# A change to a kernel

A Trainium2 kernel in Tile. Each change is traced through the code before it is run; then its result is given, and at the end why.

## The inputs

From the reference program:

~~~python
D_MODEL = 1024
BATCH = 1
SEQ = 256
DEPTH = 2
MIX_WIDTH = D_MODEL
GM_HEADS = 4
GM_WIDTH = MIX_WIDTH // 2
GM_HEAD_DIM = GM_WIDTH // GM_HEADS
GM_CHUNK = 128
GLA_HEADS = 4
GLA_WIDTH = MIX_WIDTH - GM_WIDTH
GLA_DV = GLA_WIDTH // GLA_HEADS
GLA_KEY_WIDTH = GLA_WIDTH // 2
GLA_DK = GLA_KEY_WIDTH // GLA_HEADS
GLA_GATE_RANK = 16
GLA_TAU = 16.0
GLA_CHUNK = 64
IN_COLS = 2 * GM_WIDTH + 2 * GLA_KEY_WIDTH + 2 * GLA_WIDTH + GLA_GATE_RANK
D_FF = 2816
N_EXPERTS = 8
TOP_K = 2
D_FF_EXPERT = 3584
N_DENSE = (DEPTH + 1) // 2
N_MOE = DEPTH // 2
LN_EPS = 1e-5
RMS_EPS = 1e-6
DEEPNORM_ALPHA = (2 * DEPTH) ** 0.25
DEEPNORM_BETA = (8 * DEPTH) ** -0.25
kernel_name = 'hybrid_gmlp_gla_deepnorm_moe'
_drawn_inputs = setup_inputs
def setup_inputs(seed: int = 0) -> dict:
    key = jax.random.key(seed)
    ks = jax.random.split(key, 22)
    nrm = jax.random.normal
    f32 = jnp.float32
    D = D_MODEL
    return {
        'x': nrm(ks[0], (BATCH, SEQ, D), f32),
        'w_in': nrm(ks[1], (DEPTH, D, IN_COLS), f32) * D ** -0.5,
        'gm_ws': nrm(ks[2], (DEPTH, GM_HEADS, GM_CHUNK, GM_CHUNK), f32) * GM_CHUNK ** -0.5,
        'gm_bs': 1.0 + 0.1 * nrm(ks[3], (DEPTH, GM_HEADS, GM_CHUNK), f32),
        'gm_ln_g': 1.0 + 0.1 * nrm(ks[4], (DEPTH, GM_WIDTH), f32),
        'gm_ln_b': 0.02 * nrm(ks[5], (DEPTH, GM_WIDTH), f32),
        'gla_wa2': nrm(ks[6], (DEPTH, GLA_GATE_RANK, GLA_KEY_WIDTH), f32) * GLA_GATE_RANK ** -0.5,
        'gla_ba': 0.1 * nrm(ks[7], (DEPTH, GLA_KEY_WIDTH), f32),
        'gla_norm_g': 1.0 + 0.1 * nrm(ks[8], (DEPTH, GLA_WIDTH), f32),
        'w_out': nrm(ks[9], (DEPTH, MIX_WIDTH, D), f32) * MIX_WIDTH ** -0.5 * DEEPNORM_BETA,
        'ln_mix_g': 1.0 + 0.1 * nrm(ks[10], (DEPTH, D), f32),
        'ln_mix_b': 0.02 * nrm(ks[11], (DEPTH, D), f32),
        'ffn_w_gate': nrm(ks[12], (N_DENSE, D, D_FF), f32) * D ** -0.5,
        'ffn_w_up': nrm(ks[13], (N_DENSE, D, D_FF), f32) * D ** -0.5,
        'ffn_w_down': nrm(ks[14], (N_DENSE, D_FF, D), f32) * D_FF ** -0.5 * DEEPNORM_BETA,
        'router_w': nrm(ks[15], (N_MOE, D, N_EXPERTS), f32) * D ** -0.5,
        'exp_w_gate': nrm(ks[16], (N_MOE, N_EXPERTS, D, D_FF_EXPERT), f32) * D ** -0.5,
        'exp_w_up': nrm(ks[17], (N_MOE, N_EXPERTS, D, D_FF_EXPERT), f32) * D ** -0.5,
        'exp_w_down': nrm(ks[18], (N_MOE, N_EXPERTS, D_FF_EXPERT, D), f32) * D_FF_EXPERT ** -0.5 * DEEPNORM_BETA,
        'ln_ffn_g': 1.0 + 0.1 * nrm(ks[19], (DEPTH, D), f32),
        'ln_ffn_b': 0.02 * nrm(ks[20], (DEPTH, D), f32),
    }
def setup_inputs(seed=0):
    import zlib
    import numpy as np
    out = dict(_drawn_inputs(seed))
    spreads = {}
    factors = {'gm_ln_b': 8.0, 'gla_ba': 5.099}
    for name, (base, spread) in spreads.items():
        noise = np.random.default_rng([zlib.crc32(name.encode()), seed]).standard_normal(out[name].shape)
        drawn = base * np.exp(spread * noise) if base else spread * noise
        out[name] = __import__('jax').numpy.asarray(drawn.astype(out[name].dtype))
    for name, factor in factors.items():
        out[name] = (out[name] * factor).astype(out[name].dtype)
    return out
~~~

## The kernel

This version passes the check below. Parts that the changes do not touch are left out, as marked.

~~~python
from contextlib import ExitStack
import concourse.bass as bass
import concourse.tile as tile
from concourse import mybir
from concourse.masks import make_identity
from concourse._compat import with_exitstack
F32 = mybir.dt.float32
F32R = mybir.dt.float32r
I32 = mybir.dt.int32
ET = mybir.EngineType
AF = mybir.ActivationFunctionType
ALU = mybir.AluOpType
AX = mybir.AxisListType
P = 128
D = 1024
KT = D // P
DEPTH = 2
H = 4
FF = 2816
FE = 3584
NE = 8
ALPHA = float((2 * DEPTH) ** 0.25)
LN_EPS = 1e-5
# ... lines 24 to 30 stand in the diff
HALF = 64
LEAD_E = 12
@with_exitstack
def trunk(ctx: ExitStack, tc: tile.TileContext, x, w_in, gm_ws, gm_bs, gm_ln_g, gm_ln_b, gla_wa2, gla_ba,
          gla_norm_g, w_out, ln_mix_g, ln_mix_b, ffn_g, ffn_u, ffn_d, router_w, exp_g, exp_u, exp_d,
          ln_ffn_g, ln_ffn_b, out):
    nc = tc.nc
    x = x[0]
    out = out[0]
    const = ctx.enter_context(tc.tile_pool(name="const", bufs=1))
    wt = ctx.enter_context(tc.tile_pool(name="wt", bufs=1))
    act = ctx.enter_context(tc.tile_pool(name="act", bufs=2))
    mix_only = ctx.enter_context(ExitStack())
    mix = mix_only.enter_context(tc.tile_pool(name="mix", bufs=1))
    ps_y = ctx.enter_context(tc.tile_pool(name="psy", bufs=4, space=bass.MemoryType.PSUM))
    ps_w = ctx.enter_context(tc.tile_pool(name="psw", bufs=4, space=bass.MemoryType.PSUM))
    def f4(name, dt=F32, shape=(P, D)):
        return act.tile(list(shape), dt, tag="f4", name=name, bufs=2)
    def s2(name, dt=F32, shape=(P, 512)):
        return act.tile(list(shape), dt, tag="s2", name=name, bufs=6)
    def s1(name, dt=F32, shape=(P, 256)):
        return mix.tile(list(shape), dt, tag="s1", name=name, bufs=7)
# ... lines 53 to 59 stand in the diff
        return ps_w.tile(list(shape), dt, tag="w", name=name)
    ctx.enter_context(tc.manual_schedule())
    xf = [f4(f"xin{tb}") for tb in range(2)]
    nc.sync.dma_start(xf[0], x[0:P, :])
    warm = const.tile([P, 1], F32, name="warm")
    nc.vector.memset(warm, 0.0)
    nc.scalar.activation(warm, warm, AF.Gelu)
    ident = const.tile([P, P], F32, name="ident")
    make_identity(nc, ident)
    tri = s2("tri")[:, 0:P]
    nc.gpsimd.memset(tri, 1.0 / TAU)
    nc.gpsimd.affine_select(tri, tri, pattern=[[1, P]], compare_op=ALU.is_ge, fill=0.0, base=0,
                            channel_multiplier=-1)
    nc.gpsimd.memset(tri[0:64, 64:128], 0.0)
    suf = s2("suf")[:, 0:P]
    nc.gpsimd.memset(suf, 1.0 / TAU)
    nc.gpsimd.affine_select(suf, suf, pattern=[[-1, P]], compare_op=ALU.is_ge, fill=0.0, base=-1,
                            channel_multiplier=1)
    nc.gpsimd.memset(suf[64:128, 0:64], 0.0)
    cmask = mix.tile([P, 2], F32, name="cmask")
# ... lines 80 to 82 left out
    tri_r = mix.tile([P, P], F32R, name="tri_r")
    nc.vector.tensor_copy(tri_r, tri)
    suf_r = mix.tile([P, P], F32R, name="suf_r")
    nc.vector.tensor_copy(suf_r, suf)
    cind_r = mix.tile([P, 2], F32R, name="cind_r")
# ... lines 88 to 93 left out
    for tb in range(2):
        t = mix.tile([P, 2, 2, P], F32, name=f"qbd{tb}")
        nc.gpsimd.memset(t, 0.0)
        qbd.append(t)
        t = mix.tile([P, H, P], F32, name=f"scT{tb}")
        nc.gpsimd.memset(t, 0.0)
        scT.append(t)
    idle = list(range(NS))
    room = [wt] * NS
    class Stream:
        def __init__(self):
            self.plan, self.index, self.parts, self.raw, self.held = [], {}, {}, {}, {}
# ... lines 106 to 111 left out
        def add(self, key, src, a, b, pieces=1, ticks=4, whole=False):
# ... lines 113 to 115 left out
            self.plan.append((src, a, b, pieces, self.at))
            self.at += ticks
        def cols(self, key, w, c0, n, pieces=(1, 1), ticks=None, whole=()):
            v = w[:, c0:c0 + n].rearrange("(k p) n -> p k n", p=P)
            kk = 2048 // n
            for u in range(KT // kk):
                self.add((*key, u), v[:, u * kk:u * kk + kk, :], kk, n, pieces[u] if kk > 2 else 1, ticks or kk,
                         u in whole)
        def rows(self, key, w, r0, ticks=4, pieces=1, order="(k p) n -> p k n"):
            self.add(key, w[r0:r0 + 256, :].rearrange(order, p=P), 2, D, pieces, ticks)
        def slot(self, name, dt, a, b):
            n = idle.pop(0)
            t = room[n].tile([P, 2048], dt, tag=f"w{n}", name=name)
            return t[:, 0:a * b].rearrange("p (a b) -> p a b", a=a), n
        def load(self):
            i = self.loaded
            src, a, b, pieces, _ = self.plan[i]
            self.raw[i] = r, _ = self.slot(f"r{i}", F32, a, b)
# ... lines 134 to 140 left out
        def converting(self):
# ... lines 142 to 145 left out
            r, slot = self.raw.pop(i)
            if i in self.whole:
                self.parts[i] = r, None
                self.held[i] = slot,
                self.split += 1
                return
            h, sh = self.slot(f"h{i}", F32R, a, b)
            l, sl = self.slot(f"l{i}", F32R, a, b)
# ... lines 154 to 157 left out
            idle.append(slot)
            self.parts[i] = h, l
            self.held[i] = sh, sl
            self.split += 1
        def pump(self, most=100, lead=None):
            lead = lead or self.lead
            while True:
                while self.loaded < len(self.plan) and (
                        len(idle) > 1 + max(0, self.freed + self.reserve - self.split)):
                    self.load()
                if not most or self.split >= min(self.cap, len(self.plan)) or len(idle) < 2:
# ... lines 169 to 178 left out
        def drop(self, key):
            i = self.index[key]
            if i not in self.whole:
                sh, sl = self.held[i]
                self.held[i] = sh,
                idle.append(sl)
        def free(self, key):
            assert self.index[key] == self.freed, (key, self.index[key], self.freed)
            self.parts.pop(self.freed)
            idle.extend(self.held.pop(self.freed))
            self.freed += 1
    W = Stream()
    class Task:
        def __init__(self, gen):
            self.gen, self.wait, self.over = gen, 0, False
            side.append(self)
            self.step()
        def step(self):
            try:
                self.wait = next(self.gen)
            except StopIteration:
                self.over = True
        def finish(self):
            while not self.over:
                self.step()
# ... lines 204 to 214 left out
    def mm3(ps, xh, xl, wh, wl, start, stop):
        nc.tensor.matmul(ps, xh, wh, start=start, stop=False)
        nc.tensor.matmul(ps, xh, wl, start=False, stop=False)
        nc.tensor.matmul(ps, xl, wh, start=False, stop=stop)
# ... lines 219 to 223 left out
    def load_gb(g, b, nm):
        r = []
        for v, n in ((g, "g"), (b, "b")):
            r.append([])
            for hf in range(2):
                t = s2(f"{n}{nm}{hf}")
                nc.gpsimd.dma_start(t, bcast(v[hf * 512:hf * 512 + 512], 512))
                r[-1].append(t)
        return r
    def rsqrt(dst, src, eps, n):
        nc.vector.tensor_scalar(dst, src, eps, None, op0=ALU.add)
        nc.gpsimd.tensor_tensor(dst, dst, mhalf[:, 0:n], op=ALU.pow)
    def norm(y, st, gt, bt, nm):
        mv = tiny(f"mv{nm}", 2)
        nc.vector.bn_aggr(mv, st)
        rs = tiny(f"rs{nm}", 1)
        rsqrt(rs, mv[:, 1:2], LN_EPS, 1)
        for hf in range(2):
# ... lines 242 to 250 stand in the diff
            for j in range(4):
                c = (hf * 4 + j) * P
                nc.tensor.transpose(tp[:, j, :], xf[tb][:, c:c + P], ident)
            split(xh[:, hf * 4:hf * 4 + 4, :], xl[:, hf * 4:hf * 4 + 4, :], tp)
            if hf == 0:
                yield 1
    def ln_T(py, tb, gb, nm, xT, lag, release):
        W.hold = True
        st = tiny(f"st{nm}{tb}", 12)
        for hf in range(2):
            s = slice(hf * 512, hf * 512 + 512)
            nc.vector.scalar_tensor_tensor(xf[tb][:, s], xf[tb][:, s], ALPHA, py[tb][hf], op0=ALU.mult, op1=ALU.add)
            nc.vector.bn_stats(st[:, hf * 6:hf * 6 + 6], xf[tb][:, s])
        norm(xf[tb], st, *gb, f"{nm}{tb}")
        if tb == 1:
            W.pump(1, 100)
# ... lines 267 to 271 left out
    def boundary(mm, py, gb, nm, xT, lead, release=True):
# ... lines 273 to 275 left out
        t0 = Task(ln_T(py, 0, gb, nm, xT, 9, False))
        mm(1)
        t0.finish()
        return Task(ln_T(py, 1, gb, nm, xT, 10, release))
    def products(keys, xT, n, nm, done, ready=None, paired=False):
        if paired:
            for i, key in enumerate(keys):
                ps = [psw(f"{nm}{i}{tb}") for tb in range(2)]
                for u in range(2):
                    wh, wl = W.get((*key, u))
                    for tb in range(2):
                        xh, xl = xT[tb]
                        for j in range(4):
                            k = 4 * u + j
                            mm3(ps[tb], xh[:, k, :], xl[:, k, :], wh[:, j, :], wl[:, j, :], k == 0, k == KT - 1)
# ... lines 291 to 293 left out
                    W.free((*key, u))
            return
        for tb in range(2):
            if tb == 1 and ready is not None:
                ready.finish()
            for i, key in enumerate(keys):
                p = psw(f"{nm}{i}{tb}")
                kk = 2048 // n
                for u in range(KT // kk):
                    wh, wl = W.get((*key, u))
                    xh, xl = xT[tb]
                    for j in range(kk):
                        k = u * kk + j
                        mm3(p[:, 0:n], xh[:, k, :], xl[:, k, :], wh[:, j, :], wl[:, j, :], k == 0, k == KT - 1)
                        tick()
                    if tb == 1:
                        W.free((*key, u))
                done(i, tb, p)
    def transposed_parts(sg, nm, kt):
# ... lines 313 to 320 stand in the diff
        wh, wl = W.get(key)
        for j in range(2):
            for hf in range(2):
                s = slice(hf * 512, hf * 512 + 512)
                mm3(py[hf], ck[:, j, :], cl[:, j, :], wh[:, j, s], wl[:, j, s], first and j == 0, last and j == 1)
            tick(2)
    was, wa2 = [], []
    def thin(ps, w2, xT_tb, n):
        xh, xl = xT_tb
        for k in range(KT):
            nc.tensor.matmul(ps, w2[:, k, :], xh[:, k, :], start=k == 0, stop=False)
            nc.tensor.matmul(ps[0:n, :], w2[:, k, 0:n], xl[:, k, :], start=False, stop=k == KT - 1)
    stage = mix.tile([P, P], F32, name="stage")
    nc.gpsimd.memset(stage, 0.0)
    cols = const.tile([P, H * DEPTH], F32, name="cols")
    def column_vectors():
        stp = psy("stp", (P, P))
        nc.tensor.transpose(stp, stage, ident)
        nc.vector.tensor_copy(cols, stp[:, 0:H * DEPTH])
    def bs_col(l, h):
        return cols[:, H * l + h:H * l + h + 1]
    def small_weights(l, queue, lag):
        t = s2(f"wa{l}", F32, (P, KT, 16))
        queue.dma_start(t, w_in[l, :, 2560:2576].rearrange("(k p) n -> p k n", p=P))
        t2 = mix.tile([33, 256], F32, tag="wa2", name=f"wa2_{l}")
# ... lines 346 to 348 left out
        w2 = mix.tile([P, KT, 32], F32R, tag="wa", name=f"wa{l}")
        yield lag
        split(w2[:, :, 0:16], w2[:, :, 16:32], t)
        was.append(w2)
        wa2.append(t2)
    rw = const.tile([P, KT, 2 * NE], F32R, name="rw")
    def router_weights():
        t = s2("rws", F32, (P, KT, NE))
        nc.gpsimd.dma_start(t, router_w[0].rearrange("(k p) n -> p k n", p=P))
        yield 40
        split(rw[:, :, 0:NE], rw[:, :, NE:2 * NE], t)
# ... lines 360 to 388 left out
    def mixer(l, xT, small, ready, nxT):
# ... lines 390 to 393 left out
        tasks = {}
        def gated(i, tb, p):
            if i == 0:
                tasks["gv", tb] = Task(gated_v(tb, p))
            else:
                tasks["gu", tb] = Task(gated_u(tb, p))
        def gated_v(tb, p):
            gv = s2(f"gv{l}{tb}")
            nc.scalar.activation(gv, p, AF.Gelu)
            st = tiny(f"gst{l}{tb}", 24)
            mv = tiny(f"gmv{l}{tb}", 8)
            rs = tiny(f"grs{l}{tb}", 4)
# ... lines 406 to 433 left out
        def gated_u(tb, p):
            gu = s2(f"gu{l}{tb}")
            nc.scalar.activation(gu, p, AF.Gelu)
            yield 1
            tasks["gv", tb].finish()
# ... lines 439 to 447 left out
        def attend(i, tb, p):
            if i == 0:
                pqk[tb] = p
            else:
                vs[tb] = s2(f"v{l}{tb}")
                nc.scalar.activation(vs[tb], p, AF.Copy)
        def attention():
            yield 5 if l else 14
            z = psy(f"z{l}", (P, 2, 256))
            for tb in range(2):
                if tb == 1:
                    yield 6
                    if ready is not None:
                        ready.finish()
# ... lines 462 to 468 left out
            e = s2(f"e{l}", F32, (P, 2, 256))
            lh = s2(f"lh{l}", F32R, (P, 2, 256))
            ll = s2(f"ll{l}", F32R, (P, 2, 256))
# ... lines 472 to 479 left out
            for tb in range(2):
# ... lines 481 to 489 left out
                ebs = s2(f"ebs{l}{tb}")
# ... lines 491 to 493 left out
                ebss.append(ebs)
                einvs.append(einv)
            dec = tiny(f"dec{l}", 8)
# ... lines 497 to 499 left out
            for tb in range(2):
# ... lines 501 to 503 left out
                kdm = s2(f"kdm{l}{tb}", F32, (P, 2, 256))
# ... lines 505 to 510 left out
                qks.append(ebs)
                kdms.append(kdm)
            for tb in range(2):
# ... lines 514 to 523 left out
                kTs.append(kT)
# ... lines 525 to 549 left out
            for tb in range(2):
# ... lines 551 to 561 left out
                sq = s2(f"sq{l}{tb}", F32, (P, H, P))
                nc.scalar.activation(sq, po, AF.Square)
                ms = tiny(f"ms{l}{tb}", 4)
# ... lines 565 to 567 left out
                on = sq
                for h in range(H):
                    nc.vector.scalar_tensor_tensor(on[:, h, :], po[:, h, :], ms[:, h:h + 1],
                                                   ngb[:, h * P:(h + 1) * P], op0=ALU.mult, op1=ALU.mult)
                ons[tb] = on
        def out_gate(i, tb, p):
            tasks["og", tb] = Task(gate_o(tb, p))
        def gate_o(tb, p):
            sg = s2(f"sg{l}{tb}")
            nc.scalar.activation(sg, p, AF.Silu)
            tasks["att"].finish()
            nc.vector.tensor_tensor(sg, ons[tb].rearrange("p a b -> p (a b)"), sg, op=ALU.mult)
            yield 5
            cat[tb][1] = transposed_parts(sg, f"b{l}{tb}", 4)
        tasks["att"] = Task(attention())
        products([("qk", l), ("v", l)], xT, 512, f"qv{l}", attend, ready, l == 0)
        W.lead = (9, 15)[l]
# ... lines 585 to 595 stand in the diff
            tasks["gu", tb].finish()
            if u >= 2:
                tasks["og", tb].finish()
            ch, cl = cat[tb][u // 2]
            s = slice(2 * (u % 2), 2 * (u % 2) + 2)
            row_mm(py[tb], ("wo", l, u), ch[:, s, :], cl[:, s, :], u == 0, u == 3)
            if tb == 1:
                W.free(("wo", l, u))
        out_mm(0, 0)
        out_mm(0, 1)
        return boundary(lambda tb: [out_mm(u, tb) for u in (1, 2, 3)], py, gb, f"m{l}", nxT,
                        18, l + 1 < DEPTH)
    def silu(p, nm, n=512):
        sg = s2(f"sg{nm}")
        nc.scalar.activation(sg[:, 0:n], p[:, 0:n], AF.Silu)
        return sg
    def times(sg, p, n=512):
        nc.vector.tensor_tensor(sg[:, 0:n], p[:, 0:n], sg[:, 0:n], op=ALU.mult)
# ... lines 614 to 625 left out
    def ffn(xT, ready, nxT, between):
        nu = FF // 256
        py = [[psy(f"fy{tb}{hf}") for hf in range(2)] for tb in range(2)]
        hT = {}
        def down(u, tb):
            if (u // 2, tb, 0) in hT:
                hT[u // 2, tb, 0].finish()
            ch, cl = hT[u // 2, tb]
            s = slice(2 * (u % 2), 2 * (u % 2) + 2)
            row_mm(py[tb], ("fd", u), ch[:, s, :], cl[:, s, :], u == 0, u == nu - 1)
            if tb == 1:
                W.free(("fd", u))
        for g, (c0, n) in enumerate(GROUPS):
            pgs = {}
            def finish(tb, pu, g=g, n=n):
                sg = silu(pgs[tb], f"f{g}{tb}", n)
                times(sg, pu, n)
                yield 4
                hT[g, tb] = transposed_parts(sg, f"f{g}{tb}", n // P)
            def done(i, tb, p):
                if i == 0:
                    pgs[tb] = p
                else:
                    hT[g, tb, 0] = Task(finish(tb, p))
# ... lines 650 to 659 left out
    def groups(e):
        n = [512, 1024, 1024, 1024]
        if e == NE - 1:
            n.reverse()
        return [(sum(n[:g]), n[g]) for g in range(len(n))]
    NG = len(groups(0))
# ... lines 666 to 672 left out
    def moe_plan():
        prev = None
        for e in range(NE):
# ... lines 676 to 686 left out
            W.rows(key, exp_d[0, e], groups(e)[g][0] + key[-1] * 256, pieces=pieces, order=PAIRS)
    def moe_constants():
        iota = const.tile([P, P], F32, name="iota")
        nc.gpsimd.iota(iota, pattern=[[1, P]], base=0, channel_multiplier=0, allow_small_or_imprecise_dtypes=True)
        pri = const.tile([P, NE], F32, name="pri")
        nc.gpsimd.iota(pri, pattern=[[-1, NE]], base=NE, channel_multiplier=0, allow_small_or_imprecise_dtypes=True)
        one = const.tile([P, 1], F32, name="one")
        nc.gpsimd.memset(one, 1.0)
        ecst = const.tile([P, 2], F32, name="ecst")
        nc.gpsimd.memset(ecst, 2.718281828459045)
        pair = const.tile([2 * NE, NE], F32, name="pair")
        nc.vector.tensor_tensor(pair, ident[0:2 * NE, 0:NE], ident[0:2 * NE, NE:2 * NE], op=ALU.add)
        powers = const.tile([P, NE], F32, name="powers")
        for e in range(NE):
            nc.gpsimd.memset(powers[:, e:e + 1], float(2 ** e))
        fold = const.tile([P, HALF], F32, name="fold")
        nc.vector.tensor_tensor(fold, ident[:, 0:HALF], ident[:, HALF:P], op=ALU.add)
# ... lines 704 to 709 stand in the diff
        def logits(tb):
            pl = psy(f"lg{tb}", (2 * NE, P))
            thin(pl, rw, xT[tb], NE)
            lT = s2(f"lT{tb}", F32, (2 * NE, P))
            nc.scalar.activation(lT, pl, AF.Copy)
            lTs.append(lT)
        def bc(t):
            return t.to_broadcast([P, 2, NE])
        pri_b = pri.unsqueeze(1).to_broadcast([P, 2, NE])
        def first_max(src, nm):
            m = const.tile([P, 2, 1], F32, name=f"m{nm}")
            nc.vector.tensor_reduce(m, src, axis=AX.X, op=ALU.max)
            q = const.tile([P, 2, NE], F32, name=f"q{nm}")
            nc.vector.tensor_tensor(q, src, bc(m), op=ALU.is_equal)
            nc.vector.tensor_tensor(q, q, pri_b, op=ALU.mult)
            r = const.tile([P, 2, 1], F32, name=f"r{nm}")
            nc.vector.tensor_reduce(r, q, axis=AX.X, op=ALU.max)
            nc.vector.tensor_tensor(q, q, bc(r), op=ALU.is_equal)
            return m, q
        total = const.tile([P, 2, 2], F32, name="total")
        sel = const.tile([P, 2, NE], F32, name="sel")
        rk = const.tile([P, 2, NE], F32, name="rk")
        gates = const.tile([P, 2, NE], F32, name="gates")
# ... lines 733 to 739 stand in the diff
            yield 8
            ready.finish()
            logits(1)
            yield 2
            for tb in range(2):
                nc.tensor.matmul(plt[:, tb, :], lTs[tb], pair, start=True, stop=True)
            nc.vector.tensor_copy(lg, plt)
            m1, oh1 = first_max(lg, "1")
            lg2 = const.tile([P, 2, NE], F32, name="lg2")
            nc.vector.scalar_tensor_tensor(lg2, oh1, -3.0e38, lg, op0=ALU.mult, op1=ALU.add)
            m2, oh2 = first_max(lg2, "2")
            nc.vector.tensor_tensor(sel, oh1, oh2, op=ALU.add)
            W.pump(1, 100)
            ut = s2("ut")[:, 0:P]
            nc.gpsimd.memset(ut, 1.0)
            nc.gpsimd.affine_select(ut, ut, pattern=[[1, P]], compare_op=ALU.is_ge, fill=0.0, base=-1,
                                    channel_multiplier=-1)
            yield 6
            pr = psy("pr", (P, 2, NE))
# ... lines 759 to 761 left out
            pc = psy("pc", (P, NE))
# ... lines 763 to 766 left out
            nc.vector.tensor_scalar(small, pc, HALF + 0.5, float(-HALF), op0=ALU.is_lt, op1=ALU.mult)
            bits = const.tile([P, NE], F32, name="bits")
            msum = const.tile([P, 1], F32, name="msum")
            nc.vector.scalar_tensor_tensor(bits, pc, HALF + 0.5, powers, op0=ALU.is_gt, op1=ALU.mult)
            nc.vector.tensor_reduce(msum, bits, axis=AX.X, op=ALU.add)
            nc.vector.tensor_copy(mask_i, msum)
            experts[0].one_hot()
            mask = nc.values_load(mask_i[0:1, 0:1], engines=[ET.PE, ET.Activation, ET.DVE], min_val=0,
                                  max_val=2 ** NE - 1)
            for e in range(NE):
                experts[e].wide = nc.snap(mask & 2 ** e)
            W.pump(1, 100)
            yield 1
            yield from experts[0].gather()
# ... lines 781 to 792 left out
            for tb in range(2):
# ... lines 794 to 796 left out
                nc.vector.tensor_scalar(acc[tb], xf[tb], ALPHA, None, op0=ALU.mult)
# ... lines 798 to 802 left out
        def pst(name, shape):
            if not tbanks:
                return psw(name, shape)
            tbanks.append(tbanks.pop(0))
            t = tbanks[-1]
            if len(shape) == 2:
                return t[:, 0:shape[1]]
            return t[:, 0:shape[1] * shape[2]].rearrange("p (a b) -> p a b", a=shape[1])
        class Expert:
            def __init__(self, nm, rank, gate, fewer=None):
                self.nm, self.rank, self.gate, self.fewer = nm, rank, gate, fewer
                self.wide = None
                self.hT = {}
            def cases(self, few, many):
                if self.wide is None:
                    many()
                    return
                with tc.If(self.wide > 0) as c:
                    many()
                with c.Else():
# ... lines 823 to 835 stand in the diff
                        nc.vector.tensor_scalar(self.twice[:, tb, :], slot, self.rank(tb), None, op0=ALU.is_equal)
            def parts(self, h, l, src):
                def few():
                    nc.scalar.activation(h[:, :, 0:HALF], src[:, :, 0:HALF], AF.Copy)
                    nc.vector.tensor_tensor(h[:, :, HALF:P], src[:, :, 0:HALF], h[:, :, 0:HALF].bitcast(F32),
                                            op=ALU.subtract)
                self.cases(few, lambda: split(h, l, src))
            def pick(self, p, src, columns=block_columns):
                for j in range(4):
                    for tb in range(2):
                        nc.tensor.matmul(p[:, j, :], columns(src[tb], j), self.oh[:, tb, :], start=tb == 0,
                                         stop=tb == 1)
            def gather_from_scratch(self):
                self.one_hot()
                yield 4
                yield from self.gather()
            def gather(self):
                nm = self.nm
                tp = pst(f"oht{nm}", (P, 2, P))
                for tb in range(2):
# ... lines 856 to 871 stand in the diff
                def run(ms):
                    for ps, x, w, stop in ms:
                        nc.tensor.matmul(ps, x, w, start=False, stop=stop, skip_group_check=True)
                self.cases(lambda: run(last), lambda: run([*rest, *last]))
            def product(self, units, n, nm):
                xh, xl = self.x
                nb = n // 512
                p = [psw(f"{nm}{b}") for b in range(nb)]
# ... lines 880 to 886 stand in the diff
                            s = slice(b * 512, b * 512 + 512)
                            tick()
                            if wl is None:
                                nc.tensor.matmul(p[b], self.xw[:, k, :], wh[:, j, s], start=k == 0, stop=False,
                                                 skip_group_check=True)
                                continue
                            nc.tensor.matmul(p[b], xh[:, k, :], wh[:, j, s], start=k == 0, stop=False,
                                             skip_group_check=True)
                            rest.append((p[b], xl[:, k, :], wh[:, j, s], False))
                            second = p[b], xh[:, k, :], wl[:, j, s], k == KT - 1
                            if k == KT - 1 or (u % 2, j, b) == (1, kk - 1, nb - 1):
# ... lines 898 to 904 stand in the diff
                        for free in held:
                            free()
                        held, rest, last = [], [], []
                return p
            def gated(self, pg, nm):
                t = [s2(f"sg{nm}{b}") for b in range(len(pg))]
                def all(f):
                    for o, i in zip(t, pg):
                        nc.scalar.activation(o, i, f)
                self.cases(lambda: all(AF.Copy), lambda: all(AF.Silu))
                return t
            def finish(self, g, sg, pu, lag=13):
                nm = f"e{self.nm}{g}"
                up = [s2(f"up{nm}{b}") for b in range(len(pu))]
                def copies():
                    for o, i in zip(up, pu):
                        nc.scalar.activation(o, i, AF.Copy)
                def products():
                    for o, i in zip(sg, pu):
                        times(o, i)
                self.cases(copies, products)
                self.hT[g] = []
                for b in range(len(pu)):
                    yield 4 if b else lag
                    self.hT[g].append(self.transposed(f"{nm}{b}", sg[b], up[b]))
# ... lines 930 to 938 stand in the diff
                            nc.tensor.matmul(tp[:, j, i * HALF:i * HALF + HALF], hidden_columns(t, j), fold,
                                             start=True, stop=True)
                    nc.scalar.activation(hid, tp[:, :, 0:HALF], AF.Silu)
                    nc.vector.tensor_tensor(hid, tp[:, :, HALF:P], hid, op=ALU.mult)
                    nc.vector.tensor_copy(ch[:, :, 0:HALF], hid)
                    nc.vector.tensor_tensor(ch[:, :, HALF:P], hid, ch[:, :, 0:HALF].bitcast(F32), op=ALU.subtract)
                def many():
                    for j in range(4):
                        nc.tensor.transpose(tp[:, j, :], hidden_columns(sg, j), ident)
                    split(ch, cl, tp)
                self.cases(few, many)
                return ch, cl
            def down(self, g, units, first, final):
                if first:
                    self.y = ybanks
                held, rest, last = [], ([], []), []
                for u, ((wh, wl), free, drop) in enumerate(units):
                    held.append(free)
                    ch, cl = self.hT[g][u // 2]
                    ending = final and u == 2 * len(self.hT[g]) - 1
                    for n in range(4):
# ... lines 960 to 963 left out
                        tick()
                        nc.tensor.matmul(y, ch[:, k, :], wh[:, j, s], start=first and u + j == 0, stop=False,
                                         skip_group_check=True)
                        rest[hf].append((y, cl[:, k, :], wh[:, j, s], False))
                        if (u % 2, n) == (1, 3) or ending and n == 1:
                            last = [(y, ch[:, k, :], wl[:, j, s], ending)]
                            self.last_passes(rest[hf] if ending else rest[0] + rest[1], last)
                        else:
                            nc.tensor.matmul(y, ch[:, k, :], wl[:, j, s], start=False, stop=False,
                                             skip_group_check=True)
                    if u % 2 == 0:
                        drop()
                    else:
                        for free in held:
                            free()
                        held, rest = [], ([], [])
# ... lines 980 to 987 stand in the diff
                for hf in range(2):
                    yh, yl = yp[hf]
                    s = slice(hf * 512, hf * 512 + 512)
                    for tb in range(2):
                        p = pst(f"sc{self.nm}{hf}{tb}", (P, 512))
                        nc.tensor.matmul(p, self.pt[:, tb, :], yh, start=True, stop=False)
                        nc.tensor.matmul(p, self.pt[:, tb, :], yl, start=False, stop=True)
                        sums = {"accum_out": total[:, tb, hf:hf + 1]} if self is experts[-1] else {}
                        nc.vector.scalar_tensor_tensor(acc[tb][:, s], p, self.gate(tb), acc[tb][:, s],
                                                       op0=ALU.mult, op1=ALU.add, **sums)
                    yield 2
        def stream(keys):
            for key in keys:
                yield W.get(key), lambda key=key: W.free(key), lambda key=key: W.drop(key)
        experts = [Expert(str(e), lambda tb, e=e: rk[:, tb, e:e + 1], lambda tb, e=e: gates[:, tb, e:e + 1],
                          small[:, e:e + 1]) for e in range(NE)]
        pgs = {}
        first = [None, None]
        tasks = {}
        def first_done(i, tb, p):
            if i == 0:
                pgs[tb] = p
                return
            first[tb] = silu(pgs[tb], f"e0_{tb}")
            times(first[tb], p)
        W.reserve = NQ
        tasks["route"] = Task(routing())
# ... lines 1015 to 1020 stand in the diff
        def first_hidden():
# ... lines 1022 to 1029 stand in the diff
            experts[e].down(g, stream(down_units(e, g)), g == 0, g == NG - 1)
        prev = 0, 0
        hidden_tasks = {}
        for e, ex in enumerate(experts):
            for g, (c0, n) in enumerate(groups(e)):
                if (e, g) == (0, 0):
                    continue
                if g == 0:
                    tasks["gather", e].finish()
                if (e, g) == (NE // 2, 1):
                    most = nc.values_load(cnt_i[0:1, 0:1], min_val=0, max_val=2 * P)
                sg = ex.gated(ex.product(stream(gate_units(e, g)), n, f"eg{e}{g}"), f"e{e}{g}")
                if (e, g) == (0, 1):
                    hidden_tasks[0, 0] = Task(first_hidden())
                last = (e, g) == (NE - 1, NG - 1)
                if last:
# ... lines 1046 to 1051 stand in the diff
                down(*prev)
                if prev[1] == NG - 1:
                    Task(experts[prev[0]].scatter())
# ... lines 1055 to 1061 stand in the diff
        hidden_tasks[prev].finish()
        down(*prev)
        Task(experts[prev[0]].scatter()).finish()
        with tc.If(most > P):
            num = const.tile([P, 1], F32, name="num")
            nc.vector.memset(num, 0.0)
            eid = const.tile([P, NE], F32, name="eid")
            nc.vector.tensor_scalar(eid, pri, -1.0, float(NE), op0=ALU.mult, op1=ALU.add)
            with tc.For_i(0, NE) as ei:
                mine = tiny("mine", NE)
                nc.vector.tensor_scalar(mine, eid, num, None, op0=ALU.is_equal)
                rg = tiny("rg", 4)
                for i, t in enumerate((rk, gates)):
                    for tb in range(2):
                        pick = tiny(f"pick{i}{tb}", NE)
                        nc.vector.tensor_tensor(pick, t[:, tb, :], mine, op=ALU.mult)
                        nc.vector.tensor_reduce(rg[:, i * 2 + tb:i * 2 + tb + 1], pick, axis=AX.X, op=ALU.add)
# ... lines 1079 to 1082 left out
                def units(plan):
                    own = Stream()
                    plan(own)
                    for key in list(own.index):
                        yield own.get(key), lambda key=key: own.free(key), lambda key=key: own.drop(key)
# ... lines 1088 to 1091 left out
                ex = Expert("z", lambda tb: rg[:, tb:tb + 1], lambda tb: rg[:, 2 + tb:3 + tb])
                Task(ex.gather_from_scratch()).finish()
                for g in range(FE // 512):
                    sg = ex.gated(ex.product(cols_of(exp_g, g), 512, f"egz{g}"), f"ez{g}")
                    pu = ex.product(cols_of(exp_u, g), 512, f"euz{g}")
                    Task(ex.finish(g, sg, pu)).finish()
                    ex.down(g, rows_of(g), g == 0, g == FE // 512 - 1)
                Task(ex.scatter()).finish()
            for tb in range(2):
                nc.vector.tensor_reduce(total[:, tb, :], acc[tb].rearrange("p (h n) -> p h n", h=2), axis=AX.X,
                                        op=ALU.add)
        mean, var, ssq = tiny("mean", 2), tiny("var", 2), tiny("ssq", 4).rearrange("p (t h) -> p t h", t=2)
        nc.vector.tensor_tensor(mean, total[:, :, 0], total[:, :, 1], op=ALU.add)
        nc.vector.tensor_scalar(mean, mean, -1.0 / D, None, op0=ALU.mult)
        def centre(tb, hf):
            s = slice(hf * 512, hf * 512 + 512)
            nc.scalar.activation(sq[:, tb, s], acc[tb][:, s], AF.Square, bias=mean[:, tb:tb + 1],
                                 accum_out=ssq[:, tb, hf:hf + 1])
            nc.vector.scalar_tensor_tensor(y[:, tb, s], acc[tb][:, s], mean[:, tb:tb + 1], gb[:, 0, s],
                                           op0=ALU.add, op1=ALU.mult)
        def spread(tb):
            v = var[:, tb:tb + 1]
            nc.vector.tensor_tensor(v, ssq[:, tb, 0:1], ssq[:, tb, 1:2], op=ALU.add)
            nc.vector.tensor_scalar(v, v, 1.0 / D, LN_EPS, op0=ALU.mult, op1=ALU.add)
            nc.gpsimd.tensor_tensor(v, v, mhalf[:, 0:1], op=ALU.pow)
        for tb, hf in ((0, 0), (0, 1), (1, 0)):
# ... lines 1118 to 1120 left out
        for tb in range(2):
# ... lines 1122 to 1140 left out
    for l in range(DEPTH):
# ... lines 1142 to 1162 left out
    Task(rest_of_x())
# ... lines 1164 to 1166 left out
    def small_of_1():
        small.append(mixer_small(1, nc.gpsimd))
    small = []
    ready = ffn(xT, ready, nxT, {0: lambda: Task(small_weights(1, nc.gpsimd, 40)), 1: lambda: Task(router_weights()),
# ... lines 1171 to 1178 left out
def kernel(**inputs):
# ... lines 1180 to 1184 left out
    for name in _INS:
        a = np.ascontiguousarray(inputs[name])
        arrays[f"in_{name}"] = a
        args.append(nc.dram_tensor(f"in_{name}", a.shape, mybir.dt.from_np(a.dtype), kind="ExternalInput").ap())
    args.append(nc.dram_tensor("out_0", (1, 256, D), F32, kind="ExternalOutput").ap())
# ... lines 1190 to 1193 left out
~~~

## The check

Each version is built for the chip and then run in the instruction-level simulator with its race detector on. The run must end, and the outputs must be finite and agree with the reference within bounds. A version can fail by a data race, a semaphore race, a deadlock, NaN or inf, wrong values, a read of memory that it has not written, or a refusal by the build. The simulator fills memory that was never written with NaN and refuses most reads of bytes that still belong to an earlier tile. Tile gives a tile its slot at its first write; tiles of one tag take their slots in the order in which the code first writes them, while other ready work may be reordered; a deadlock over slots is found when the kernel is built.

## Change 1, to the kernel above

~~~diff
--- before.py
+++ after.py
@@ -24,7 +24,7 @@
 RMS_EPS = 1e-6
 TAU = 16.0
 NS = 16
-NX = 2
+NX = 4
 NR = 6
 NQ = 3
 NC = 5
@@ -53,7 +53,7 @@
     def m2(name, shape=(P, 512)):
         return mix.tile(list(shape), F32, tag="m2", name=name, bufs=5)
     def tiny(name, n, dt=F32):
-        return act.tile([P, n], dt, tag="tiny", name=name, bufs=10, padded_shape=[P, 32])
+        return act.tile([P, n], dt, tag="tiny", name=name, bufs=7, padded_shape=[P, 32])
     def psy(name, shape=(P, 512), dt=F32):
         return ps_y.tile(list(shape), dt, tag="y", name=name)
     def psw(name, shape=(P, 512), dt=F32):
@@ -242,9 +242,13 @@
             s = slice(hf * 512, hf * 512 + 512)
             nc.vector.scalar_tensor_tensor(y[:, s], y[:, s], mv[:, 0:1], gt[hf], op0=ALU.subtract, op1=ALU.mult)
             nc.vector.scalar_tensor_tensor(y[:, s], y[:, s], rs, bt[hf], op0=ALU.mult, op1=ALU.add)
+    def x_parts(nm):
+        return [act.tile([P, KT, P], F32R, tag=f"x{i}", name=f"x{i}{nm}", bufs=1) for i in "hl"]
+    def slot_parts(nm):
+        t = wt.tile([P, 2048], F32R, tag=f"w{NS + NX}", name=f"x{nm}").rearrange("p (i k n) -> p i k n", i=2, k=KT)
+        return t[:, 0], t[:, 1]
     def to_T(tb, nm, xT):
-        xh = act.tile([P, KT, P], F32R, tag="xh", name=f"xh{nm}{tb}")
-        xl = act.tile([P, KT, P], F32R, tag="xl", name=f"xl{nm}{tb}")
+        xh, xl = x_parts(f"{nm}{tb}") if tb == 0 else slot_parts(f"{nm}{tb}")
         xT[tb] = xh, xl
         for hf in range(2):
             tp = psw(f"tp{nm}{tb}{hf}", (P, 4, P))
@@ -313,8 +317,8 @@
         tp = psw(f"th{nm}", (P, 4, P))
         for j in range(kt):
             nc.tensor.transpose(tp[:, j, :], sg[:, j * P:(j + 1) * P], ident)
-        ch = act.tile([P, 4, P], F32R, tag="ch", name=f"ch{nm}", bufs=4)
-        cl = act.tile([P, 4, P], F32R, tag="cl", name=f"cl{nm}", bufs=4)
+        ch = mix.tile([P, 4, P], F32R, tag="ch", name=f"ch{nm}", bufs=4)
+        cl = mix.tile([P, 4, P], F32R, tag="cl", name=f"cl{nm}", bufs=4)
         split(ch[:, 0:kt, :], cl[:, 0:kt, :], tp[:, 0:kt, :])
         return ch, cl
     def row_mm(py, key, ck, cl, first, last):
@@ -585,11 +589,6 @@
         products([("gv", l), ("gu", l)], xT, 512, f"gm{l}", gated)
         W.lead = 12
         products([("og", l)], xT, 512, f"og{l}", out_gate)
-        if l == DEPTH - 1:
-            mix_only.close()
-            more = ctx.enter_context(tc.tile_pool(name="more", bufs=1))
-            room.extend([more] * NX)
-            idle.extend(range(NS, NS + NX))
         gb = load_gb(ln_mix_g[l], ln_mix_b[l], f"mix{l}")
         py = [[psy(f"wo{l}{tb}{hf}") for hf in range(2)] for tb in range(2)]
         def out_mm(u, tb):
@@ -704,6 +703,10 @@
         return iota, pri, one.to_broadcast([P, P]), ecst, pair, fold, powers
     def moe(xT, ready, consts):
         iota, pri, ones, ecst, pair, fold, powers = consts
+        mix_only.close()
+        more = ctx.enter_context(tc.tile_pool(name="more", bufs=1))
+        room.extend([more] * NX + [wt])
+        idle.extend(range(NS, NS + NX))
         lg = const.tile([P, 2, NE], F32, name="lg")
         plt = psy("plt", (P, 2, NE))
         lTs = []
@@ -733,7 +736,9 @@
         cnt_i = const.tile([P, 1], I32, name="cnt_i")
         mask_i = const.tile([P, 1], I32, name="mask_i")
         small = const.tile([P, NE], F32, name="small")
-        acc = [room[-1].tile([P, D], F32, name=f"acc{tb}") for tb in range(2)]
+        acc = [more.tile([P, D], F32, name=f"acc{tb}") for tb in range(2)]
+        def hidden_parts(nm):
+            return [more.tile([P, 4, P], F32R, tag=t, name=f"{t}{nm}", bufs=2) for t in ("ch", "cl")]
         def routing():
             yield 2
             logits(0)
@@ -823,13 +828,14 @@
                     few()
             def one_hot(self):
                 nm = self.nm
-                self.oh = act.tile([P, 2, P], F32, tag="oh", name=f"oh{nm}", bufs=1)
+                if self.fewer is not None:
+                    slot = s2(f"slot{nm}")[:, 0:P]
+                self.oh = s2(f"oh{nm}", F32, (P, 2, P))
                 self.twice = self.oh
                 for tb in range(2):
                     nc.vector.tensor_scalar(self.oh[:, tb, :], iota, self.rank(tb), None, op0=ALU.is_equal)
                 if self.fewer is not None:
                     self.twice = s2(f"oh2{nm}", F32, (P, 2, P))
-                    slot = s2(f"slot{nm}")[:, 0:P]
                     nc.vector.tensor_scalar(slot, iota, HALF - 0.5, self.fewer, op0=ALU.is_ge, op1=ALU.mult)
                     nc.vector.tensor_tensor(slot, slot, iota, op=ALU.add)
                     for tb in range(2):
@@ -856,16 +862,14 @@
                     nc.tensor.transpose(tp[:, tb, :], self.twice[:, tb, :], ident)
                 self.pt = act.tile([P, 2, P], F32R, tag="pt", name=f"pt{nm}")
                 nc.scalar.activation(self.pt, tp, AF.Copy)
-                xh = act.tile([P, KT, P], F32R, tag="xh", name=f"exh{nm}")
-                xl = act.tile([P, KT, P], F32R, tag="xl", name=f"exl{nm}")
-                self.x = xh, xl
+                self.x = xh, xl = x_parts(f"e{nm}")
                 for hf in range(2):
                     p = pst(f"gx{nm}{hf}", (P, 4, P))
                     self.pick(p, [xf[tb][:, hf * 512:hf * 512 + 512] for tb in range(2)])
                     self.parts(xh[:, hf * 4:hf * 4 + 4, :], xl[:, hf * 4:hf * 4 + 4, :], p)
                     if hf == 0:
                         if self.wide is not None:
-                            self.xw = room[-1].tile([P, 4, P], F32, tag="xw", name=f"xw{nm}", bufs=2)
+                            self.xw = more.tile([P, 4, P], F32, tag="xw", name=f"xw{nm}", bufs=1)
                             nc.scalar.activation(self.xw, p, AF.Copy)
                         yield 2
             def last_passes(self, rest, last):
@@ -880,7 +884,8 @@
                 kk = 2048 // n
                 held, rest, last = [], [], []
                 for u, ((wh, wl), free, drop) in enumerate(units):
-                    held.append(free)
+                    if wl is not None:
+                        held.append(free)
                     for j in range(kk):
                         k = kk * u + j
                         for b in range(nb):
@@ -898,7 +903,9 @@
                                 last.append(second)
                             else:
                                 nc.tensor.matmul(*second[0:3], start=False, stop=False, skip_group_check=True)
-                    if u % 2 == 0:
+                    if wl is None:
+                        free()
+                    elif u % 2 == 0:
                         drop()
                     if u % 2 and (nb > 1 or u == 1):
                         self.last_passes(rest, last)
@@ -930,9 +937,8 @@
                 W.cap = len(W.plan)
             def transposed(self, nm, sg, up):
                 tp = pst(f"th{nm}", (P, 4, P))
-                ch = act.tile([P, 4, P], F32R, tag="ch", name=f"ch{nm}", bufs=4)
-                cl = act.tile([P, 4, P], F32R, tag="cl", name=f"cl{nm}", bufs=4)
-                hid = room[-1].tile([P, 4, HALF], F32, tag="hid", name=f"hid{nm}", bufs=2)
+                ch, cl = hidden_parts(nm)
+                hid = cl[:, :, 0:HALF].bitcast(F32)
                 def few():
                     for i, t in enumerate((sg, up)):
                         for j in range(4):
@@ -980,8 +986,8 @@
             def scatter(self):
                 yp = []
                 for hf in range(2):
-                    yh = act.tile([P, 512], F32R, tag="ch", name=f"yh{self.nm}{hf}", bufs=4)
-                    yl = act.tile([P, 512], F32R, tag="cl", name=f"yl{self.nm}{hf}", bufs=4)
+                    yh = s2(f"yh{self.nm}{hf}", F32R)
+                    yl = s2(f"yl{self.nm}{hf}", F32R)
                     split(yh, yl, self.y[hf])
                     yp.append((yh, yl))
                 yield 3
@@ -1015,6 +1021,7 @@
         products([("eg", 0, 0), ("eu", 0, 0)], xT, 512, "e0", first_done, ready)
         while W.hold:
             tasks["route"].step()
+        idle.append(NS + NX)
         W.lead, W.reserve = LEAD_E, NC
         for i, t in enumerate((ybanks, ybanks, tbanks, tbanks)):
             t.append(psy(f"bank{i}"))
@@ -1022,8 +1029,7 @@
             yield 4
             p = pst("gh", (P, 4, P))
             experts[0].pick(p, first, hidden_columns)
-            ch = act.tile([P, 4, P], F32R, tag="ch", name="che0f", bufs=4)
-            cl = act.tile([P, 4, P], F32R, tag="cl", name="cle0f", bufs=4)
+            ch, cl = hidden_parts("e0f")
             experts[0].parts(ch, cl, p)
             experts[0].hT[0] = [(ch, cl)]
         def down(e, g):
@@ -1046,6 +1052,8 @@
                     W.cap = W.index[up_units(e, g)[-1]] + 2
                 pu = ex.product(stream(up_units(e, g)), n, f"eu{e}{g}")
                 task = Task(ex.finish(g, sg, pu, 3 if last else 13))
+                if g == NG - 1 and e + 1 < NE:
+                    tasks["gather", e + 1] = Task(experts[e + 1].gather())
                 W.cap = len(W.plan) - 2 if last else len(W.plan)
                 if prev in hidden_tasks:
                     hidden_tasks[prev].finish()
@@ -1055,7 +1063,7 @@
                 prev = e, g
                 hidden_tasks[e, g] = task
                 if g == NG - 2 and e + 1 < NE:
-                    tasks["gather", e + 1] = Task(experts[e + 1].gather_from_scratch())
+                    experts[e + 1].one_hot()
         gb, y, sq = [W.slot(nm, F32, 2, D)[0] for nm in ("gb", "y", "sq")]
         for i, v in enumerate((ln_ffn_g[1], ln_ffn_b[1])):
             nc.sync.dma_start(gb[:, i, :], bcast(v, D))
~~~

### Trace

1. Hunks in order.
 - `NX` 2→4. `tiny` bufs 10→7.
 - `x_parts` gives tags `xh`/`xl` one buffer each. `slot_parts` puts block 1 of xT in `wt` tag `w20`.
 - `transposed_parts`: `ch`/`cl` move from `act` to `mix`.
 - `mix_only.close()`, `more` and the new slots move from mixer 1 to `moe`. `room` gains 4 of `more` and one `wt`.
 - `acc` stays in `more`, which it now names directly instead of as `room[-1]`. `hidden_parts` gives `ch`/`cl` in `more`, bufs=2, where experts had bufs=4.
 - `one_hot`: `oh` becomes an `s2` tile. `gather` uses `x_parts`; `xw` bufs 2→1.
 - `product`: whole units are freed at once.
 - `transposed`: `hid` becomes a view of `cl`. `scatter`: `yh`/`yl` become `s2` tiles.
 - `idle.append(NS + NX)` follows the first products. `first_hidden` uses `hidden_parts`. The gather task moves to after the last up product; `one_hot` stays at `NG - 2`.

2. Indices: `room` has 16 + 4 + 1 = 21 entries, so index 20 is `wt` and `self.slot` forms tag `w20`, shape [P, 2048], as `slot_parts` does. Slot 20 enters `idle` only after `products(...)` and the `while W.hold` loop. `logits(1)`, the other reader of xT[1], stands at routing tick 10 and those products run 32 ticks. Closed.

3. Does expert 0's `xh` displace xT[0] too early? The routing yields printed before `experts[0].gather()` sum to 2+8+2+6+1 = 19 ticks. `products` with n=512 spends 8 ticks per key, so the tb=0 reads of xT[0] end at tick 16. Unseen yields could only move the gather later. Closed. For later experts, `Task(experts[e + 1].gather())` follows `pu = ex.product(...)` of the last group, the last read of the old `xh` and `xl`; the old `xw` is not read after it either. Closed.

4. Is `mix` closed while in use? The pending `ready` task writes through `slot_parts` (`wt`), `psw` and `act` tiles. FFN and mixer downs, which read the `mix` `ch`/`cl`, are emitted before `moe`. No printed reader remains.

5. `s2` has 6 slots.
 - Expert e, group 2: `finish` holds sg×2 and up×2. Its first pair goes at tick 13 of the 16-tick `down`, so 2 remain. `one_hot` adds `oh`, `slot`, `oh2`: 5.
 - Group 3: `oh`, `oh2`, sg×2, up×2 = 6, then `gather` reads `oh2` and `oh`.
 - (7, 0): sg1 and up1 remain (released at tick 17, `down` spends 16), plus four from `scatter`: 6.
 - (0, 1): `first[0]`, `first[1]`, `oh`, sg×2 = 5; `first_hidden` drains three before `up`.
 Exactly six at most among the printed tiles. Closed.

6. `tiny` with 7: a gated_v holds 3 and is finished by `tasks["gv", tb].finish()` one tick into gated_u. `dec` and `ms` add 2. The tail holds `mean`, `var`, `ssq`. No printed overlap reaches 8; lines 406 to 433 are left out.

7. Does `hid` over `cl` destroy needed data? In `few`, `hid` is written by ScalarE, updated by VectorE and copied and subtracted into `ch`. `cl` is read only through `rest`, which `last_passes` runs only in the wide branch, where `split(ch, cl, tp)` wrote it. Operands are PSUM and SBUF on ScalarE and VectorE, one PSUM input each, legal by the Trainium skill's PSUM page. Values close. Whether the builder minds an F32 write into an F32R tile is unknown.

8. Early `free()` of a whole unit: `free` asserts `self.index[key] == self.freed`. A whole unit 0 is freed first and unit 1 afterwards, so order holds. Lines 676 to 686, which name the whole units, are left out. No later pass reads a whole unit, because that branch does `continue` before adding to `rest`. Closed as far as printed.

9. Space in the expert phase, KiB: `wt` +8; `act` −8 (xh/xl) −16 (ch/cl) −1 (oh) −0.375 (tiny); `more` +16 (slots) +8 (ch/cl) −2 (xw) −2 (hid). Net +2.625. In the mixer phase: +8 −25.375 +16 = −1.375. The full total needs left-out tiles and the kernel's build settings, so no refusal can be derived.

10. `ch`/`cl` with bufs=2, normal group. `down(prev)` for n=1024 has 4 units, 4 ticks each. Block 0 is read for u=0 and 1, block 1 for u=2 and 3. The wide branch's deferred reads of block 0 are emitted at `(u % 2, n) == (1, 3)`, tick 8. The new group's `finish` has lag 13, so its first `transposed` falls at u=3, n=0. Block 0 is done; live are block 1 and the new one: 2. The second comes at tick 17, after `down`. A 512 predecessor has one block and 8 ticks. Closed for lag 13.

11. The last group: `groups(7)` is reversed to [1024, 1024, 1024, 512]. At (7, 3), `last` is true and the task is `ex.finish(g, sg, pu, 3 if last else 13)`, lag 3. Next `hidden_tasks[prev].finish()` ensures that both blocks of (7, 2) exist, holding both `ch` slots and both `cl` slots. Then `down(7, 2)` starts:
 - tick 1: u=0, n=0
 - tick 2: u=0, n=1
 - tick 3: u=0, n=2, where the task resumes and runs `self.transposed("e730", ...)`, calling `hidden_parts`.
 A third pair is first written while block 0 still has reads at u=0 n=2 through u=1 n=3, and block 1 at u=2 and 3. Three live, two slots. With the former bufs=4 this fitted.

12. Can the third pair wait harmlessly? Its first write is inside `self.cases(few, many)`, that is `tc.If(self.wide > 0)` with `Else`, since experts[7].wide is set. Tile schedules an If as a discrete unit that does not interleave with outside instructions. The reads that would release block 0 are outside it and later in program order: `nc.tensor.matmul(y, ch[:, k, :], wh[:, j, s], ...)`. `manual_schedule()` is also in force. The write in the If waits for a release behind the If, and the matmuls cannot come before it. That is a slot cycle, met when the kernel is built.

13. Other places: the runtime-loop expert uses 512 groups and finishes each task before its down, one block at a time. `pt` keeps two buffers for experts e and e+1. `pst` uses stay within single steps. Nothing else found.

14. Ranking: the `ch`/`cl` overflow at (7, 3) follows from printed counts and does not depend on data. Space (+2.625 KiB) and the F32 view over F32R remain only possible. The forecast is a deadlock over the `ch`/`cl` slots at build, with some doubt over how the builder orders work around the If.

Verdict before the run: it deadlocks (chance of passing: 10 in 100).

### Result

The version deadlocked.

~~~text
DeadlockException: Deadlock detected!
Tile che730_11528 (needed by I-11530, BassTileConditionalBlock from kernel.py::825) is waiting for a slot of tag 'ch' of pool 'more' (bufs=2); all of that tag's slots are held by che720_11390, che721_11434.
If the tiles on a line above must be live at the same time, raise bufs= for their tag or give some of them another tag.
  line 1198, in kernel: with tile.TileContext(nc) as tc:
~~~

## Trying a fix

Steps 11 and 12 found this fault: `che730` finds both `ch` slots of `more` held by `che720` and `che721`. The lag `3 if last else 13` no longer fits `bufs=2`. The default lag of 13 puts the write after block 0's reads and needs no extra space.

~~~diff
--- before.py
+++ after.py
@@ -1052,5 +1052,5 @@
                     W.cap = W.index[up_units(e, g)[-1]] + 2
                 pu = ex.product(stream(up_units(e, g)), n, f"eu{e}{g}")
-                task = Task(ex.finish(g, sg, pu, 3 if last else 13))
+                task = Task(ex.finish(g, sg, pu))
                 if g == NG - 1 and e + 1 < NE:
                     tasks["gather", e + 1] = Task(experts[e + 1].gather())
~~~

In `down(7, 2)` block 0's deferred reads are emitted at tick 8 and `che730` now follows at tick 13, so two pairs suffice, as in the earlier 1024-wide groups. `sg` and `up` stay live longer, but only two `s2` tiles are then held. No space is added. The left risk is a fault that the deadlock hid: the pool total, the F32 view `hid` over `cl`, or the runtime-loop expert. Chance of passing: 77 in 100.

The patched version was refused by the build.

~~~text
DOES NOT COMPILE: [INTERNAL_ERROR] [NCC_INLA001] Unhandled exception with message: === BIR verification failed ===
Reason: Instruction output is consumed by FP32r matmult I-3985 but is not rounded to FP32r
Instruction: I-3775
Opcode: Activation
Instruction Source: (Activation: I-3775)Source Kernel "kernel:"File "kernel.py",line 947
Output index: 0
Argument AP:
Access Pattern: [[512,128],[128,4],[1,64]]
Offset: 0
Memory Location: {cle010_3759}@SB<0,227232>(128x2048)#Internal DebugInfo: <cle010_3759||[128, 4, 128]>
~~~

### A second try, on top of the first

The slot deadlock is gone, so the first cause was right; a fault that it hid now shows. The verifier rejects I-3775, an Activation on `cle010_3759` with 64 columns in each of four blocks. That is the write of `hid`, since change 1 set `hid = cl[:, :, 0:HALF].bitcast(F32)`. The `AF.Silu` in `few` thus writes plain F32 into a tile whose F32R form feeds the matmul I-3985, through `rest` and `last_passes`. The other branch does not excuse it. A repair needs F32 room for `hid` outside any matmul's F32R tile. In `few` all reads of `sg` precede the activation, and nothing reads `sg` afterwards, so its first 256 columns can hold `hid` at no cost in space. No second printed F32 write into an F32R tile was found.

~~~diff
--- before.py
+++ after.py
@@ -939,5 +939,5 @@
                 tp = pst(f"th{nm}", (P, 4, P))
                 ch, cl = hidden_parts(nm)
-                hid = cl[:, :, 0:HALF].bitcast(F32)
+                hid = sg[:, 0:4 * HALF].rearrange("p (a b) -> p a b", a=4)
                 def few():
                     for i, t in enumerate((sg, up)):
~~~

`cl` is then written only by `split`, as F32R. `hid` overwrites `sg` after the eight column groups of products have filled `tp`, and Tile orders that write behind their reads. The tile `sg` is already 512 F32 columns wide, so 256 fit and no slot or byte is added. What may still fail is something in a left-out line, or a race or value fault that only the simulated run reaches. Chance of passing: 83 in 100.

The patched version passed the check.

The pass confirms both repairs together: the later write of the third pair and an F32 home for `hid`; neither was run alone against a finished check, and the patched version was not run on a chip. The patch cures both faults. It gives up the early start of the last hidden task, by more ticks than needed, since block 0's last reads stand at tick 8, and it holds `sg` a little longer.

## Why change 1 failed

The rule that decides the first fault: a tile takes its slot at its first write, so a write that cannot be moved behind the reads that free a slot must find one of its `bufs` slots free at that point. It comes from the text of the check, with the conditional block under `manual_schedule()` as the reason why the write stays put. Before the change `bufs=4` in `act` covered the three pairs that are live at lag 3 and the two that are live at lag 13.

The second fault needs its own rule, which the build's message gives: an Activation's output that an FP32r matmul reads has to be written rounded to FP32r, and here the verifier holds this also against a write in the branch whose values the matmul does not use. An F32 view does not change which tile is written. Before the change `hid` was an F32 tile of its own in `room[-1]`, so `cl` received only the output of `split`.

On a chip. The build stops while the instructions are being ordered, so no program exists and nothing reaches a chip.

The trace in hindsight. The forecast was right. Step 11 decided it and step 12 found the conditional that waits. Steps 11 and 10 also give the numbers for the repair: 4 ticks per unit, tick 3 at u=0 n=2, lag 13 at u=3 n=0.

Step 7 raised the second fault and left it open as unknown; the first try's run settled it against the change. Step 14 ranked it below the slots, and the build did meet the slots first. Step 9's total space is settled too: the patched version, which adds no tile, was built and passed.

Step 12 leans on how `manual_schedule()` keeps order, which is not printed; steps 10 and 11 assume what `tick` does in left-out lines. Step 6 rests partly on lines 406 to 433, step 8 on 676 to 686; the pass bears out both outcomes.

To carry over. When the buffers of a tag are cut, count live tiles at every place where the writer's lag differs, the special last group included. A tile first written inside a conditional needs its slot's earlier readers that stand outside that conditional to be issued before it. Do not borrow an F32R matmul operand as F32 scratch, even in a branch whose values no matmul uses; a dead F32 tile serves.
